# A change to a kernel

A Trainium2 kernel in raw Bass for eight cores. Each change is traced through the code before it is run; then its result is given, and at the end why.

## The reference

~~~python
import math
import jax, jax.numpy as jnp
from jax import lax
import numpy as np
D_MODEL = 1024
BATCH = 4
SEQ = 8192
DEPTH = 1
HEAD_DIM = 64
HEADS_PER_GROUP = 4
DILATED_PATTERNS = ((128, 1), (512, 4), (2048, 16))
N_GROUPS_A = 3
N_HEADS_A = N_GROUPS_A * HEADS_PER_GROUP
ATTN_WIDTH = N_HEADS_A * HEAD_DIM
ATTN_OUT_WIDTH = HEADS_PER_GROUP * HEAD_DIM
ALIBI_SPAN = 8.0
MASK_VALUE = -1e30
CONV_WIDTH = 768
CONV_K = 3
N_BRANCHES = 2
IN_COLS = 3 * ATTN_WIDTH + 3 * CONV_WIDTH + N_BRANCHES * D_MODEL
N_EXPERT_GROUPS = 4
EXPERTS_PER_GROUP = 8
N_EXPERTS = N_EXPERT_GROUPS * EXPERTS_PER_GROUP
TOP_K_WITHIN = 2
EXPERT_FF = 512
RMS_EPS = 1e-6
kernel_name = "hybrid_dilated_attn_shortconv_hmoe_encoder"
def rmsnorm(x, g):
    xf = x.astype(jnp.float32)
    y = xf * lax.rsqrt(jnp.mean(xf * xf, axis=-1, keepdims=True) + RMS_EPS) * g.astype(jnp.float32)
    return y.astype(x.dtype)
def alibi_slopes(n):
    return np.array([2.0 ** (-ALIBI_SPAN * (i + 1) / n) for i in range(n)], dtype=np.float32)
def dilated_window_attention(q, k, v, window, dilation, slopes):
    B, S, H, E = q.shape
    half = window // (2 * dilation)
    blk = half
    L = S // dilation
    nblk = -(-L // blk)
    Lp = nblk * blk
    def strided(a):
        return a.reshape(B, L, dilation, H, E).transpose(0, 2, 1, 3, 4)
    qs = jnp.pad(strided(q), ((0, 0), (0, 0), (0, Lp - L), (0, 0), (0, 0)))
    qs = qs.reshape(B, dilation, nblk, blk, H, E)
    def neighbours(a):
        ap = jnp.pad(strided(a), ((0, 0), (0, 0), (blk, Lp - L + blk), (0, 0), (0, 0)))
        return jnp.concatenate(
            [ap[:, :, s * blk:s * blk + Lp].reshape(B, dilation, nblk, blk, H, E) for s in range(3)],
            axis=3)
    ks = neighbours(k)
    vs = neighbours(v)
    scores = jnp.einsum('bdnqhe,bdnkhe->bdnhqk', qs, ks).astype(jnp.float32) * (E ** -0.5)
    qi = jnp.arange(blk)[:, None]
    kc = jnp.arange(3 * blk)[None, :]
    delta = kc - blk - qi
    key_pos = jnp.arange(nblk)[:, None, None] * blk - blk + kc[None]
    valid = (jnp.abs(delta) <= half)[None] & (key_pos >= 0) & (key_pos < L)
    dist = (jnp.abs(delta) * dilation).astype(jnp.float32)
    scores = scores - slopes.astype(jnp.float32)[:, None, None] * dist
    scores = jnp.where(valid[:, None], scores, MASK_VALUE)
    m = jnp.max(scores, axis=-1, keepdims=True)
    p = jnp.exp(scores - m)
    denom = jnp.sum(p, axis=-1, keepdims=True)
    out = jnp.einsum('bdnhqk,bdnkhe->bdnqhe', p, vs.astype(jnp.float32))
    out = out / jnp.moveaxis(denom, 3, 4)
    lse = jnp.moveaxis((m + jnp.log(denom))[..., 0], 3, 4)
    out = out.reshape(B, dilation, Lp, H, E)[:, :, :L].transpose(0, 2, 1, 3, 4).reshape(B, S, H, E)
    lse = lse.reshape(B, dilation, Lp, H)[:, :, :L].transpose(0, 2, 1, 3).reshape(B, S, H)
    return out, lse
def dilated_attention_mixer(q, k, v):
    B, S, _ = q.shape
    shp = (B, S, N_GROUPS_A, HEADS_PER_GROUP, HEAD_DIM)
    q, k, v = q.reshape(shp), k.reshape(shp), v.reshape(shp)
    slopes = jnp.asarray(alibi_slopes(N_HEADS_A).reshape(N_GROUPS_A, HEADS_PER_GROUP))
    outs, lses = [], []
    for g, (window, dilation) in enumerate(DILATED_PATTERNS):
        o, l = dilated_window_attention(q[:, :, g], k[:, :, g], v[:, :, g], window, dilation, slopes[g])
        outs.append(o)
        lses.append(l)
    outs = jnp.stack(outs, axis=0)
    w = jax.nn.softmax(jnp.stack(lses, axis=0), axis=0)
    merged = jnp.sum(w[..., None] * outs, axis=0)
    return merged.reshape(B, S, ATTN_OUT_WIDTH).astype(q.dtype)
def short_conv_mixer(b_gate, c_gate, x_in, conv_w):
    u = c_gate * x_in
    kern = conv_w.astype(u.dtype)[:, None, :]
    conv = lax.conv_general_dilated(u, kern, window_strides=(1,), padding=((CONV_K // 2, CONV_K // 2),),
                                    dimension_numbers=('NWC', 'WIO', 'NWC'), feature_group_count=CONV_WIDTH)
    return b_gate * conv
def hierarchical_moe(h, w_route_group, b_route_group, w_route_expert, b_route_expert, w1, w3, w2):
    B, S, D = h.shape
    t = h.reshape(B * S, D)
    coarse = (t @ w_route_group).astype(jnp.float32) + b_route_group.astype(jnp.float32)
    fine = (t @ w_route_expert).astype(jnp.float32) + b_route_expert.astype(jnp.float32)
    fine = fine.reshape(-1, N_EXPERT_GROUPS, EXPERTS_PER_GROUP)
    p_group = jax.nn.softmax(coarse, axis=-1)
    g_idx = lax.top_k(coarse, 1)[1][:, 0]
    pg = jnp.take_along_axis(p_group, g_idx[:, None], axis=1)[:, 0]
    fine_sel = jnp.take_along_axis(fine, g_idx[:, None, None], axis=1)[:, 0]
    p_exp = jax.nn.softmax(fine_sel, axis=-1)
    top_vals, top_idx = lax.top_k(p_exp, TOP_K_WITHIN)
    gate_w = pg[:, None] * top_vals / jnp.sum(top_vals, axis=-1, keepdims=True)
    expert_id = g_idx[:, None] * EXPERTS_PER_GROUP + top_idx
    combine = jnp.sum(jax.nn.one_hot(expert_id, N_EXPERTS, dtype=jnp.float32) * gate_w[..., None], axis=1)
    combine = combine.astype(t.dtype)
    out = jnp.zeros_like(t)
    for e in range(N_EXPERTS):
        hid = jax.nn.silu(t @ w1[e]) * (t @ w3[e])
        out = out + combine[:, e:e + 1] * (hid @ w2[e])
    return out.reshape(B, S, D)
def setup_inputs(seed: int = 0) -> dict:
    key = jax.random.key(seed)
    ks = jax.random.split(key, 20)
    f32 = jnp.float32
    D = D_MODEL
    def nrm(k, shape, fan_in):
        return jax.random.normal(k, shape, f32) * (fan_in ** -0.5)
    return {
        "x": jax.random.normal(ks[0], (BATCH, SEQ, D), f32),
        "norm_mix_g": 1.0 + 0.02 * jax.random.normal(ks[1], (DEPTH, D), f32),
        "w_in": nrm(ks[2], (DEPTH, D, IN_COLS), D),
        "b_gate": 0.01 * jax.random.normal(ks[3], (DEPTH, N_BRANCHES * D), f32),
        "conv_w": nrm(ks[4], (DEPTH, CONV_K, CONV_WIDTH), CONV_K),
        "w_attn_out": nrm(ks[5], (DEPTH, ATTN_OUT_WIDTH, D), ATTN_OUT_WIDTH),
        "w_conv_out": nrm(ks[6], (DEPTH, CONV_WIDTH, D), CONV_WIDTH),
        "w_out": nrm(ks[7], (DEPTH, D, D), D),
        "norm_ffn_g": 1.0 + 0.02 * jax.random.normal(ks[8], (DEPTH, D), f32),
        "w_route_group": nrm(ks[9], (DEPTH, D, N_EXPERT_GROUPS), D),
        "b_route_group": 0.01 * jax.random.normal(ks[10], (DEPTH, N_EXPERT_GROUPS), f32),
        "w_route_expert": nrm(ks[11], (DEPTH, D, N_EXPERTS), D),
        "b_route_expert": 0.01 * jax.random.normal(ks[12], (DEPTH, N_EXPERTS), f32),
        "w1": nrm(ks[13], (DEPTH, N_EXPERTS, D, EXPERT_FF), D),
        "w3": nrm(ks[14], (DEPTH, N_EXPERTS, D, EXPERT_FF), D),
        "w2": nrm(ks[15], (DEPTH, N_EXPERTS, EXPERT_FF, D), EXPERT_FF),
        "norm_final_g": 1.0 + 0.02 * jax.random.normal(ks[16], (D,), f32),
    }
def reference(x, norm_mix_g, w_in, b_gate, conv_w, w_attn_out, w_conv_out, w_out, norm_ffn_g,
              w_route_group, b_route_group, w_route_expert, b_route_expert, w1, w3, w2, norm_final_g):
    B, S, D = x.shape
    split_at = [ATTN_WIDTH, 2 * ATTN_WIDTH, 3 * ATTN_WIDTH,
                3 * ATTN_WIDTH + CONV_WIDTH, 3 * ATTN_WIDTH + 2 * CONV_WIDTH, 3 * ATTN_WIDTH + 3 * CONV_WIDTH]
    for l in range(DEPTH):
        h = rmsnorm(x, norm_mix_g[l])
        proj = h @ w_in[l]
        q, k, v, bg, cg, xin, gate_logits = jnp.split(proj, split_at, axis=-1)
        y_a = dilated_attention_mixer(q, k, v) @ w_attn_out[l]
        y_b = short_conv_mixer(bg, cg, xin, conv_w[l]) @ w_conv_out[l]
        gates = jax.nn.sigmoid(gate_logits + b_gate[l]).reshape(B, S, N_BRANCHES, D)
        merged = gates[:, :, 0] * y_a + gates[:, :, 1] * y_b
        x = x + merged @ w_out[l]
        h2 = rmsnorm(x, norm_ffn_g[l])
        x = x + hierarchical_moe(h2, w_route_group[l], b_route_group[l], w_route_expert[l],
                                 b_route_expert[l], w1[l], w3[l], w2[l])
    return rmsnorm(x, norm_final_g)
~~~

## The kernel

This version passes the check below. Parts that the changes do not touch are left out, as marked.

~~~python
import numpy as np
from contextlib import ExitStack
import concourse.bass as bass
import concourse.mybir as mybir
from concourse.bass_utils import run_bass_kernel_spmd
F32 = mybir.dt.float32
BF16 = mybir.dt.bfloat16
I32 = mybir.dt.int32
AF = mybir.ActivationFunctionType
ALU = mybir.AluOpType
AX = mybir.AxisListType
D = 1024
# ... lines 13 to 21 left out
NE = 32
# ... lines 23 to 27 left out
NTOK = 2 * U
NTT = NTOK // 128
NSLOT_T = 95
NTK = 96
RING = 6
WROW = 12288
RC = 128 + 128 + 32 + 4 + 8 + 1 + 5 + 2
# ... lines 35 to 41 left out
        self.fn = fn
# ... lines 43 to 48 left out
class Buf:
    __slots__ = ("name", "w", "r", "sem", "cnt", "bar")
    def __init__(self, name, bar=True):
        self.name = name
        self.bar = bar
        self.w = None
        self.r = {}
        self.sem = None
        self.cnt = 0
class Sched:
# ... lines 59 to 72 left out
    def _wait(self, eng, ev):
        if ev is None:
            return
        sem, val = ev
        if eng == "pe" and sem is self.esem["pe"]:
            return
        key = id(sem)
        if self.waited[eng].get(key, 0) >= val:
            return
        self.waited[eng][key] = val
        self.prog[eng].append(("w", None, sem, val))
# ... lines 84 to 90 left out
    def _commit(self, ev, reads, writes):
        sem, val = ev
# ... lines 93 to 97 left out
    def op(self, eng, fns, reads=(), writes=()):
        self._deps(eng, reads, writes)
        if not isinstance(fns, (list, tuple)):
            fns = [fns]
        calls = [f(REC) for f in fns]
        for c in calls[:-1]:
            self.prog[eng].append(("i", c, None, 0))
        self.ecnt[eng] += 1
        sem = self.esem[eng]
        self.prog[eng].append(("i", calls[-1], sem, 1))
        ev = (sem, self.ecnt[eng])
        self._commit(ev, reads, writes)
        self.ninstr += len(fns)
        return ev
    def dma(self, q, fn, reads=(), writes=(), sembuf=None):
        self._deps(q, reads, writes)
        b = sembuf
        if b.sem is None:
# ... lines 116 to 119 left out
            else:
                b.sem = self.es.enter_context(self.nc.semaphore("ds%d" % self.nsem))
# ... lines 122 to 125 left out
        self.prog[q].append(("i", fn(REC), b.sem, 16))
# ... lines 127 to 129 left out
    def replay(self, eng, e):
        for kind, c, sem, inc in self.prog[eng]:
# ... lines 132 to 135 left out
            else:
# ... lines 137 to 151 left out
                if sem is not None:
# ... lines 153 to 158 left out
    def run(self, eng, fn, reads=()):
# ... lines 160 to 171 left out
def build_nc(NU):
    nc = bass.Bass("TRN2", target_bir_lowering=False)
    es_outer = ExitStack()
    with es_outer as es:
        S = Sched(nc, es)
# ... lines 177 to 219 left out
        b_const = Buf("const")
# ... lines 221 to 225 left out
        arena = sb("arena", [128, ARENA // 4], F32)
        def view(off, shape, dt):
            n = 1
            for s_ in shape[1:]:
                n *= s_
            esz = 2 if dt == BF16 else 4
            nb = n * esz
            assert off % 4 == 0 and nb % 4 == 0 and off + nb <= ARENA, (off, nb)
            ap = arena[:, off // 4:(off + nb) // 4]
            if dt != F32:
                ap = ap.bitcast(dt)
            if len(shape) == 3:
                ap = ap.rearrange("p (a b) -> p a b", a=shape[1])
            elif len(shape) == 4:
                ap = ap.rearrange("p (a b c) -> p a b c", a=shape[1], b=shape[2])
            return ap
        KB = 1024
        banks = [es.enter_context(nc.psum_tensor("bank%d" % i, [128, 512], F32)) for i in range(8)]
        pb = [Buf("bank%d" % i) for i in range(8)]
# ... lines 245 to 248 left out
        rc = sb("rconst_sb", [128, RC], F32)[:, :]
        Lb = sb("lower_bf", [128, 128], BF16)[:, :]
        ones_sq = sb("ones_sq", [128, 128], BF16)[:, :]
        iob = sb("iota_bf", [128, 128], BF16)[:, :]
        b_rc2 = Buf("rc2")
        S.dma("pool", lambda e: e.dma_start(out=ident_bf[:, :], in_=ident_d[:, :]), writes=[b_ident], sembuf=b_ident)
        def load_consts():
            for q, b, dst, src in (
                    ("sp", b_const, g1col[:, :], g1_d[:, :]),
                    ("sp", b_const, g2col[:, :], g2_d[:, :]),
                    ("sp", b_const, bgate[:, :], bg_d[:, :]),
                    ("sp", b_const, cwcol[:, :, :], cw_d.rearrange("p (c k) -> p c k", k=3)),
                    ("sp", b_const, br_bc[:, 0:4], brg_d.partition_broadcast(128)),
                    ("sp", b_const, br_bc[:, 4:36], bre_d.partition_broadcast(128)),
                    ("sp", b_const, kbias[:, :], kb_d[:, :]),
                    ("sp", b_const, rc[:, :], rc_d[:, :]),
                    ("pool", b_constp, wr_bf[:, :, 0:4], wrg_d.rearrange("(c p) n -> p c n", p=128)),
                    ("pool", b_constp, wr_bf[:, :, 4:36], wre_d.rearrange("(c p) n -> p c n", p=128))):
                S.dma(q, lambda e, dst=dst, src=src: e.dma_start(out=dst, in_=src), sembuf=b)
            for b in (b_const, b_constp):
# ... lines 269 to 275 left out
        def norm_rstd(si):
# ... lines 277 to 280 left out
            S.op("pool", lambda e: e.tensor_scalar(out=cb, in0=ca, scalar1=1.0 / D, scalar2=1e-6, op0=ALU.mult, op1=ALU.add),
# ... lines 282 to 284 left out
        def norm_fin(src_ap, src_bufs, gcol, dst_ap, dst_buf, xn_ap, xn_buf, si, pbank, on_dve=False):
            st = b_stat[si % 64]
            cc = stat_c[:, si % 64:si % 64 + 1]
            if on_dve:
                S.op("dve", lambda e: e.tensor_scalar(out=xn_ap, in0=src_ap, scalar1=cc, scalar2=None, op0=ALU.mult),
# ... lines 290 to 296 left out
            S.op("dve", lambda e: e.tensor_tensor(out=dst_ap, in0=pt[:, :, :], in1=gcol[:, :].unsqueeze(2).to_broadcast([128, 8, 128]), op=ALU.mult),
                 reads=[pb[pbank], b_const], writes=[dst_buf])
        b_wb = Buf("wb", bar=False)
        pc = [0]
        def precast(n):
            if pc[0] >= 3 * NE:
                return
            S._wait("pool", (S.esem["pe"], S.ecnt["pe"]))
            while n > 0 and pc[0] < 3 * NE:
# ... lines 306 to 308 left out
                js = slice(j * 4096, (j + 1) * 4096)
                S.dma("pool", lambda e, ex=ex, js=js: e.dma_start(out=wb_d[ex][:, js], in_=wexp_d[ex][:, js]), sembuf=b_wb)
            b_wb.w = (b_wb.sem, b_wb.cnt)
        logits = view(198 * KB, [128, NTT, 36], F32)
        b_log = Buf("logits")
# ... lines 314 to 332 left out
        class P1:
# ... lines 334 to 344 left out
                    norm_sq(self.xts[k], [self.bxt[k]], self.sq, b_sq, self.si0 + i)
                    norm_rstd(self.si0 + i)
            def fin(self, i):
                k, m = i % len(self.xts), i % len(self.xns)
# ... lines 349 to 354 stand in the diff
            wqkv = view(A1 + 16 * KB, [128, 3, 8, 256], BF16)
            b_wqkv = [Buf("wqkv_%d" % j) for j in range(3)]
            ab_sb = view(A3 + 12 * KB, [128, 6, 512], F32)
            b_ab = Buf("abias")
# ... lines 359 to 362 left out
            if u == 0:
# ... lines 364 to 369 left out
                S.op("dve", lambda e: e.memset(ones_sq[:, :], 1.0), writes=[b_rc2])
# ... lines 371 to 382 left out
                S.op("dve", [lambda e: e.tensor_copy(out=Lb[:, :], in_=rc[:, 0:128]), lambda e: e.tensor_copy(out=iob[:, :], in_=rc[:, 128:256])],
                     reads=[b_const], writes=[b_rc2])
# ... lines 385 to 401 left out
            NSL = 4
# ... lines 403 to 417 left out
            for g in range(3):
# ... lines 419 to 424 left out
                def evac(dst, src, reads, writes):
                    nonlocal evac_i
                    evac_i += 1
                    if evac_i % 2 == 0:
                        S.op("act", lambda e: e.copy(out=dst, in_=src), reads=reads, writes=writes)
                    else:
                        S.op("dve", lambda e: e.tensor_copy(out=dst, in_=src), reads=reads, writes=writes)
                for c in range(2):
                    for tb in range(4):
                        bk = pbi % 4
                        pbi += 1
                        t0 = hcol(u, HALO + tb * 512)
                        S.op("pe", [lambda e, dc=dc, bk=bk, c=c, t0=t0: e.matmul(banks[bk][:, :], lhsT=wqkv[:, 0, dc, c * 128:(c + 1) * 128],
                                                                              rhs=hT[:, dc, t0:t0 + 512], start=(dc == 0), stop=(dc == 7))
                                    for dc in range(8)], reads=[bw[0], b_hT[t0 // 512]], writes=[pb[bk]])
                        S.op("act", lambda e: e.copy(out=q_sb[0:64, c, 0, tb * 512:(tb + 1) * 512], in_=banks[bk][0:64, :]), reads=[pb[bk]], writes=[b_q])
                        S.op("dve", lambda e: e.tensor_copy(out=q_sb[64:128, c, 1, tb * 512:(tb + 1) * 512], in_=banks[bk][64:128, :]), reads=[pb[bk]], writes=[b_q])
                precast(1)
                for c in range(2):
                    if c == 1:
                        precast(1)
                    for e0, kn in kblocks:
                        bk = pbi % 4
                        pbi += 1
                        t0 = hcol(u, e0)
                        S.op("pe", [lambda e, dc=dc, bk=bk, c=c, t0=t0, kn=kn: e.matmul(banks[bk][:, 0:kn], lhsT=wqkv[:, 1, dc, c * 128:(c + 1) * 128],
                                                                              rhs=hT[:, dc, t0:t0 + kn], start=(dc == 0), stop=(dc == 7))
                                    for dc in range(8)], reads=[bw[1]] + b_hT[t0 // 512:(t0 + kn - 1) // 512 + 1], writes=[pb[bk]])
                        evac(k_sb[:, c, e0 - kbase:e0 - kbase + kn], banks[bk][:, 0:kn], [pb[bk]], [b_k])
# ... lines 454 to 456 left out
                for i0 in range(0, len(vlist), 2):
                    if i0 == 8:
                        precast(1)
                    bk = pbi % 4
# ... lines 461 to 486 left out
                def emit_S(i):
                    r, j, kk = steps[i]
                    kt = j + kk
                    bk = 2 + (i % NSL)
# ... lines 491 to 505 left out
                def emit_rest(i):
                    r, j, kk = steps[i]
# ... lines 508 to 510 left out
                    nb = 6 + ((i // 2) % 2)
# ... lines 512 to 524 left out
                    if kk == 1:
                        qs = r + dil * 128 * j
                        dst = acc_od[:, :, sl_(qs, dil)]
# ... lines 528 to 605 left out
            def conv_out(c, tb, it):
# ... lines 607 to 616 left out
                S.op("dve", lambda e: e.tensor_tensor(out=ybT[:, c, o:o + 512], in0=c1, in1=banks[4 + ss][:, :], op=ALU.mult),
# ... lines 618 to 641 left out
            if u + 1 < NU:
# ... lines 643 to 653 left out
            for dcol in range(8):
# ... lines 655 to 657 left out
                for tb in range(4):
                    if tb == 1 or (tb == 3 and dcol < 4):
                        precast(1)
                    blk = slice(tb * 512, (tb + 1) * 512)
                    ob0 = hcol(u, HALO + tb * 512)
                    oblk = slice(ob0, ob0 + 512)
                    gs = 2 * (it4 % 2)
                    bYA, bYB, bG0, bG1 = [(4 * it4 + i) % 7 for i in range(4)]
                    if u + 1 < NU and it4 < 24:
# ... lines 667 to 671 left out
                    if it4 in (26, 28, 30):
                        k = (it4 - 26) // 2
                        if u + 1 < NU:
                            for ev in [b_xt[k].w] + list(b_xt[k].r.values()):
# ... lines 676 to 691 left out
                    S.op("act", lambda e: e.activation(out=g0s, in_=banks[bG0][:, :], func=AF.Sigmoid, bias=bgate[:, dcol:dcol + 1]),
                         reads=[pb[bG0], b_const], writes=[b_gt[gs]])
                    S.op("act", lambda e: e.activation(out=g1s, in_=banks[bG1][:, :], func=AF.Sigmoid, bias=bgate[:, 8 + dcol:9 + dcol]),
                         reads=[pb[bG1], b_const], writes=[b_gt[gs + 1]])
                    S.op("dve", lambda e: e.tensor_tensor(out=g0s, in0=g0s, in1=banks[bYA][:, :], op=ALU.mult),
                         reads=[pb[bYA]], writes=[b_gt[gs]])
                    S.op("dve", lambda e: e.tensor_tensor(out=g1s, in0=g1s, in1=banks[bYB][:, :], op=ALU.mult),
                         reads=[pb[bYB]], writes=[b_gt[gs + 1]])
                    S.op("dve", lambda e: e.tensor_tensor(out=mrg[:, dcol, blk], in0=g0s, in1=g1s, op=ALU.add),
# ... lines 701 to 707 left out
            def p4_wout(ot):
                for half in range(2):
                    bk = (ot % 2) * 2 + half
                    hs = slice(half * 512, (half + 1) * 512)
                    S.op("pe", [lambda e, dcol=dcol: e.matmul(banks[bk][:, :], lhsT=mrg[:, dcol, ot * 128:(ot + 1) * 128],
                                                              rhs=wout_sb[:, dcol, hs], start=(dcol == 0), stop=(dcol == 7))
                                for dcol in range(8)], reads=[b_mrg[ot // 4], b_wout], writes=[pb[bk]])
                    S.op("dve", lambda e: e.tensor_tensor(out=acc[ot % NXI][:, hs], in0=banks[bk][:, :], in1=acc[ot % NXI][:, hs], op=ALU.add),
                         reads=[pb[bk]], writes=[b_xin[ot % NXI]])
# ... lines 717 to 720 left out
                S.dma("sp", lambda e: e.dma_start(out=xn_d[r0:r0 + 128, :], in_=xns4[i]), reads=[b_xn4[i]], sembuf=b_xn4[i])
                S.dma("sp", lambda e: e.dma_start(out=x1_d[r0:r0 + 128, :], in_=acc[ot % NXI]), reads=[b_xin[ot % NXI]], sembuf=b_xin[ot % NXI])
            def p4_router(ot):
                bk = 7
                S.op("pe", [lambda e, dc=dc: e.matmul(banks[bk][:, 0:36], lhsT=h2T[ot % 3][:, dc, :], rhs=wr_bf[:, dc, :],
# ... lines 726 to 732 stand in the diff
                p1 = P1(u + 1, 24, 8, [view((166 + 4 * i) * KB, [128, D], F32) for i in range(4)], b_xt[0:4], xs_, b_xn[0:2], sqm, (6,), 40, False)
                for i in range(4):
                    p1.dma(i)
            for ot in range(3):
                p4_wout(ot)
# ... lines 738 to 744 stand in the diff
                    norm_sq(acc[(ot + 2) % NXI], [b_xin[(ot + 2) % NXI]], sq4, b_sq4, ot + 2)
                    norm_rstd(ot + 2)
                p4_rest(ot)
                if ot >= 1:
                    p4_router(ot - 1)
                if ot >= 1 and ot + NXI - 1 < NT_OWN:
                    load_xin(ot + NXI - 1)
                if u + 1 < NU:
                    if ot % 2 == 0:
                        p1.stat(ot // 2)
                    else:
                        p1.fin(ot // 2)
                        p1.dma(ot // 2 + 4)
# ... lines 758 to 766 stand in the diff
        tok2_i = view(KEEP + 256, [128, NTK], I32)
# ... lines 768 to 818 stand in the diff
        ntl_i = rv([128, NE], I32)
        epx = [rv([128, 16 + NE]) for _ in range(2)]
        offs = rv([128, NE])
        Sv = cmpj
        SE = tmp4.rearrange("p t g e -> p t (g e)")
        hi_f = rv([128, 2, T])
        lo_f = rv([128, 2, T])
        lo_b = rv([128, 2, T], BF16)
        hi_b = rv([128, 2, T], BF16)
        lo_i = rv([128, 2, T], I32)
        tokp = rv([128, NTK])
        tokf = rv([128, NTK])
        ge = rv([128, NE])
        gm1 = rv([128, NE])
        nem = rv([128, NE])
        ek = rv([128, 4])
        cmp6 = rv([128, 5])
# ... lines 836 to 849 stand in the diff
        ring_at = lambda r, o, n: ring8[:, bass.ds(r + 2 * o, 2 * n)].bitcast(BF16)
        regs = {}
        def ring_load(j):
            def go(e):
                regs["ld"] = (S.reg(e, "ld_e", tab_i[j:j + 1, 0:1], NE - 1), S.reg(e, "ld_s", tab_i[j:j + 1, 2:3], (RING - 1) * WB, 1024),
# ... lines 855 to 858 left out
                                              cond=Late(lambda: regs["ld"][2])),
                  reads=[b_wb], writes=[b_ring[j % RING]], sembuf=b_ring[j % RING])
        def gather(j):
            S.dma("pool", lambda e: e.indirect_dma_start(out=xg[j % NXG], out_offset=None, in_=xn_d,
# ... lines 863 to 896 stand in the diff
            S.op("dve", lambda e, a_=a_, b_=b_, sft=sft: e.tensor_tensor(out=b_[:, 16:16 + T, :], in0=a_[:, 16:16 + T, :],
                                                                         in1=a_[:, 16 - sft:16 + T - sft, :], op=ALU.add),
                 writes=[b_pf])
            cur = 1 - cur
        Mi = pfx[cur]
        for hf in range(2):
            tsl = slice(hf * 16, (hf + 1) * 16)
            psl = slice(15 + hf * 16, 31 + hf * 16)
            S.op("pe", [lambda e, hf=hf, tsl=tsl: e.matmul(banks[hf][:, :], lhsT=Lb, rhs=Mb[:, tsl, :].rearrange("p t e -> p (t e)"), start=True, stop=False),
                        lambda e, hf=hf, psl=psl: e.matmul(banks[hf][:, :], lhsT=ones_sq, rhs=Mi[:, psl, :].rearrange("p t e -> p (t e)"), start=False, stop=True)],
                 reads=[b_rc2, b_M, b_pf], writes=[pb[hf]])
        S.op("pe", lambda e: e.matmul(banks[2][:, 0:NE], lhsT=ones_sq, rhs=Mi[:, 15 + T, :], start=True, stop=True),
             reads=[b_rc2, b_pf], writes=[pb[2]])
        dv(lambda e: e.tensor_copy(out=nsb, in_=banks[2][:, 0:NE]), [pb[2]])
        dv(lambda e: e.tensor_scalar(out=ntl_i, in0=nsb, scalar1=127.0, scalar2=None, op0=ALU.add))
        dv(lambda e: e.tensor_single_scalar(out=ntl_i, in_=ntl_i, scalar=7, op=ALU.arith_shift_right))
        dv(lambda e: e.tensor_copy(out=ntl, in_=ntl_i))
        dv(lambda e: e.tensor_copy(out=epx[0][:, 16:16 + NE], in_=ntl))
        cur = 0
        for sft in (1, 2, 4, 8, 16):
            a_, b_ = epx[cur], epx[1 - cur]
            dv(lambda e, a_=a_, b_=b_, sft=sft: e.tensor_tensor(out=b_[:, 16:16 + NE], in0=a_[:, 16:16 + NE],
                                                                in1=a_[:, 16 - sft:16 + NE - sft], op=ALU.add))
            cur = 1 - cur
        ends = epx[cur][:, 16:16 + NE]
        dv(lambda e: e.tensor_tensor(out=offs, in0=ends, in1=ntl, op=ALU.subtract))
        dv(lambda e: e.tensor_scalar(out=offs, in0=offs, scalar1=128.0, scalar2=None, op0=ALU.mult))
        dv(lambda e: e.tensor_scalar(out=nem, in0=nsb, scalar1=0.0, scalar2=None, op0=ALU.is_gt))
        dv(lambda e: e.tensor_scalar(out=ge, in0=ends, scalar1=pcol, scalar2=None, op0=ALU.is_le))
        dv(lambda e: e.tensor_scalar(out=gm1, in0=ends, scalar1=1.0, scalar2=pcol, op0=ALU.add, op1=ALU.is_le))
        dv(lambda e: e.tensor_reduce(out=ek[:, 0:1], in_=ge, axis=AX.X, op=ALU.add))
        dv(lambda e: e.tensor_reduce(out=ek[:, 1:2], in_=gm1, axis=AX.X, op=ALU.add))
        dv(lambda e: e.tensor_tensor(out=gm1, in0=ge, in1=nem, op=ALU.mult))
        dv(lambda e: e.tensor_reduce(out=ek[:, 2:3], in_=gm1, axis=AX.X, op=ALU.add))
        dv(lambda e: e.tensor_tensor(out=ek[:, 3:4], in0=ek[:, 0:1], in1=ek[:, 1:2], op=ALU.not_equal))
        dv(lambda e: e.tensor_scalar(out=ek[:, 0:1], in0=ek[:, 0:1], scalar1=float(NE - 1), scalar2=None, op0=ALU.min))
        dv(lambda e: e.tensor_scalar(out=cmp6, in0=rc[:, 301:306], scalar1=ek[:, 2:3], scalar2=None, op0=ALU.is_le))
        dv(lambda e: e.tensor_reduce(out=q6, in_=cmp6, axis=AX.X, op=ALU.add))
        dv(lambda e: e.scalar_tensor_tensor(out=ek[:, 2:3], in0=q6, scalar=-float(RING), in1=ek[:, 2:3], op0=ALU.mult, op1=ALU.add))
        dv(lambda e: e.tensor_scalar(out=ek[:, 2:3], in0=ek[:, 2:3], scalar1=float(2 * WROW), scalar2=None, op0=ALU.mult))
        S.op("dve", lambda e: e.tensor_copy(out=tab_i, in_=ek), reads=[b_r], writes=[b_tab])
# ... lines 938 to 942 left out
        for hf in range(2):
            dv(lambda e, hf=hf: e.tensor_tensor(out=Sv[:, hf * 16:(hf + 1) * 16, :], in0=banks[hf][:, :].rearrange("p (t e) -> p t e", e=NE),
                                                in1=offs.unsqueeze(1).to_broadcast([128, 16, NE]), op=ALU.add), [pb[hf]])
        for kk, Ex in ((0, E1), (1, E2)):
            dv(lambda e, Ex=Ex: e.tensor_tensor(out=SE, in0=Sv, in1=Ex, op=ALU.mult))
            dv(lambda e, kk=kk: e.tensor_reduce(out=slot_f[:, kk, :], in_=SE, axis=AX.X, op=ALU.add))
        dv(lambda e: e.tensor_copy(out=slot_i, in_=slot_f))
        dv(lambda e: e.tensor_single_scalar(out=lo_i, in_=slot_i, scalar=127, op=ALU.bitwise_and))
        dv(lambda e: e.tensor_copy(out=lo_f, in_=lo_i))
# ... lines 952 to 971 stand in the diff
        S.op("dve", lambda e: e.scalar_tensor_tensor(out=tokf, in0=banks[3][:, 2 * NTK:3 * NTK], scalar=-4.0 * NTOK, in1=tokf, op0=ALU.mult, op1=ALU.add),
             reads=[pb[3]], writes=[b_r])
        S.op("dve", lambda e: e.tensor_scalar(out=tokf, in0=tokf, scalar1=4.0 * NTOK, scalar2=None, op0=ALU.add), writes=[b_r])
        S.op("dve", lambda e: e.tensor_copy(out=tok2_i, in_=tokf), reads=[b_r], writes=[b_tok])
# ... lines 976 to 978 left out
        dv(lambda e: e.tensor_tensor(out=ctmp, in0=coarse, in1=bc(cmax, 4), op=ALU.subtract), LG)
        S.op("act", lambda e: e.activation(out=ctmp, in_=ctmp, func=AF.Exp), writes=[b_r])
        dv(lambda e: e.tensor_reduce(out=csum, in_=ctmp, axis=AX.X, op=ALU.add))
        dv(lambda e: e.reciprocal(out=pg, in_=csum))
        dv(lambda e: e.tensor_tensor(out=dl, in0=m1, in1=m2, op=ALU.subtract))
        S.op("act", lambda e: e.activation(out=sg, in_=dl, func=AF.Sigmoid), writes=[b_r])
        dv(lambda e: e.tensor_tensor(out=w1v, in0=pg, in1=sg, op=ALU.mult), (), [b_gate])
        dv(lambda e: e.tensor_tensor(out=w2v, in0=pg, in1=w1v, op=ALU.subtract), (), [b_gate])
# ... lines 987 to 996 left out
        NYS = 4
        ys = [view(o2 + 8 * KB + i * 4 * KB, [128, D], F32) for i in range(NYS)]
        b_ys = [Buf("ys%d" % i) for i in range(NYS)]
        assert o2 + 24 * KB <= 168 * KB
        def m_xT(j):
# ... lines 1002 to 1005 left out
            S.op("dve", lambda e: e.tensor_tensor(out=xT[j % 3], in0=pt[:, :, :], in1=g2col[:, :].unsqueeze(2).to_broadcast([128, 8, 128]), op=ALU.mult),
                 reads=[pb[0], b_const], writes=[b_xT[j % 3]])
# ... lines 1008 to 1016 left out
        def m_B(j):
            S.op("pe", [lambda e, dc=dc: e.matmul(banks[2][:, :], lhsT=xT[j % 3][:, dc, :], rhs=rw(j, 4096 + dc * 512, 512), start=(dc == 0), stop=(dc == 7))
                        for dc in range(8)], reads=[b_xT[j % 3], b_ring[j % RING]], writes=[pb[2]])
            S.op("dve", lambda e: e.tensor_tensor(out=hid[j % 2], in0=sas[j % 2], in1=banks[2][:, :], op=ALU.mult),
# ... lines 1021 to 1026 left out
        def m_down(j):
            for hf in range(2):
                bk = 4 + 2 * (j % 2) + hf
                S.op("pe", [lambda e, fc=fc, hf=hf, bk=bk: e.matmul(banks[bk][:, :], lhsT=hT2[j % 2][:, fc, :],
                                                                    rhs=Late(lambda: ring_at(regs["pe%d" % (j % 2)], 8192 + fc * 1024 + hf * 512, 512)),
                                                                    start=(fc == 0), stop=(fc == 3)) for fc in range(4)],
                     reads=[b_hT2[j % 2], b_ring[j % RING]], writes=[pb[bk]])
                dst = ys[j % NYS][:, hf * 512:(hf + 1) * 512]
                if hf == 0:
                    S.op("act", lambda e, bk=bk, dst=dst: e.copy(out=dst, in_=banks[bk][:, :]), reads=[pb[bk]], writes=[b_ys[j % NYS]])
                else:
                    S.op("dve", lambda e, bk=bk, dst=dst: e.tensor_copy(out=dst, in_=banks[bk][:, :]), reads=[pb[bk]], writes=[b_ys[j % NYS]])
            S.dma("pool", lambda e: e.indirect_dma_start(out=z_d, out_offset=bass.IndirectOffsetOnAxis(ap=tok2_i[:, j:j + 1], axis=0),
# ... lines 1040 to 1104 left out
        def _(e):
            S.replay("pe", e)
        @block.scalar
        def _(e):
            S.replay("act", e)
        @block.vector
        def _(e):
            S.replay("dve", e)
        @block.gpsimd
        def _(e):
            S.replay("pool", e)
        @block.sync
        def _(e):
# ... lines 1118 to 1125 left out
        for kk in range(2):
# ... lines 1127 to 1144 left out
def route_consts():
    rc = np.zeros((128, RC), dtype=np.float32)
# ... lines 1147 to 1157 left out
def make_core_inputs(x, weights, n_cores, NU, seq_len):
    B, Sx, _ = x.shape
# ... lines 1160 to 1199 left out
def run(x, weights, n_cores, NU):
    if NU not in _NC_CACHE:
        _NC_CACHE[NU] = build_nc(NU)
    nc = _NC_CACHE[NU]
    B, Sx, _ = x.shape
# ... lines 1205 to 1207 left out
    return np.concatenate(outs, axis=0).reshape(B, Sx, D)
# ... lines 1209 to 1220 left out
~~~

## The check

Each version is built for the chip and then run in the instruction-level simulator with its race detector on. The run must end, and the outputs must be finite and agree with the reference within bounds. A version can fail by a data race, a semaphore race, a deadlock, NaN or inf, wrong values, a read of memory that it has not written, or a refusal by the build. The simulator fills memory that was never written with NaN and refuses most reads of bytes that still belong to an earlier tile. The race detector takes semaphore waits and drains, with what follows from them, as order. Queue order serves between TensorE's matmuls and transposes, except in the row-tile case below; on another engine it does not order a compute instruction's write after an earlier compute instruction's read, whatever the distance. It also counts as data races, when nothing orders them, two engines on one PSUM bank and 32-partition quadrant, reads included; two matmuls from different row tiles of one tiling mode into one bank and quadrant; and two Pool instructions in which different Q7 cores both read or both write the same 16 partitions, the cores being counted from each operand's start partition. A wait on an engine's compute instruction covers its earlier compute instructions. Most reads of SBUF or PSUM bytes last written under another tensor's name are refused, padding included.

## Change 1, to the kernel above

~~~diff
--- before.py
+++ after.py
@@ -349,6 +349,79 @@
                 c = hcol(self.u, (self.t0 + i) * 128)
                 norm_fin(self.xts[k], [self.bxt[k]], g1col, hT[:, :, c:c + 128], b_hT[c // 512], self.xns[m], self.bxn[m],
                          self.si0 + i, self.banks[i % len(self.banks)], on_dve=self.dve_odd and i % 2 == 1)
+        T = NTT
+        off = [0, 0]
+        def rv(shape, dt=F32):
+            n = 1
+            for s_ in shape[1:]:
+                n *= s_
+            nb = (n * (2 if dt == BF16 else 4) + 63) // 64 * 64
+            if off[0] + nb > off[1]:
+                off[0], off[1] = regions.pop(0)
+            assert off[0] + nb <= off[1], (off, nb)
+            v = view(off[0], shape, dt)
+            off[0] += nb
+            return v
+        regions = [(80 * KB, 96 * KB), (166 * KB, 180 * KB)]
+        iota = rc[:, 128:256]
+        j128 = rc[:, 256:288]
+        c4 = rc[:, 288:292]
+        c8 = rc[:, 292:300]
+        pcol = rc[:, 300:301]
+        b_r = Buf("router")
+        b_log0 = Buf("logits0")
+        def dv(fn, rd=(), wr=None):
+            S.op("dve", fn, reads=[b_const] + list(rd), writes=[b_r] if wr is None else [b_r] + list(wr))
+        cmax = rv([128, T])
+        eq4 = rv([128, T, 4])
+        oh = rv([128, T, 4])
+        ctmp = rv([128, T, 4])
+        csum = rv([128, T])
+        pg = rv([128, T])
+        tmp4 = rv([128, T, 4, 8])
+        fs = rv([128, T, 8])
+        fs2 = rv([128, T, 8])
+        v8 = rv([128, T, 8])
+        m1 = rv([128, T])
+        m2 = rv([128, T])
+        vm = rv([128, T])
+        oh1 = rv([128, T, 8])
+        oh2 = rv([128, T, 8])
+        E1 = rv([128, T, NE])
+        E2 = rv([128, T, NE])
+        Mb = rv([128, T, NE], BF16)
+        pfx = [rv([128, 16 + T, NE], BF16) for _ in range(2)]
+        coarse = logits[:, :, 0:4]
+        fine = logits[:, :, 4:36].rearrange("p t (g e) -> p t g e", g=4)
+        LG = [b_log]
+        b_M = Buf("Mb")
+        b_pf = Buf("pfx")
+        def bc(ap, n):
+            return ap.unsqueeze(2).to_broadcast([128, ap.shape[1], n])
+        def token_local(ts):
+            h = T // 2
+            co, fi, o_, e4, v_, f_, f2 = coarse[:, ts, :], fine[:, ts], oh[:, ts, :], eq4[:, ts, :], v8[:, ts, :], fs[:, ts, :], fs2[:, ts, :]
+            a1, a2, cm, vx = m1[:, ts], m2[:, ts], cmax[:, ts], vm[:, ts]
+            def first_hot(val, mx, n, cw, scr, dst):
+                yield lambda e: e.tensor_tensor(out=scr, in0=val, in1=bc(mx, n), op=ALU.is_equal)
+                yield lambda e: e.tensor_tensor(out=scr, in0=scr, in1=cw.unsqueeze(1).to_broadcast([128, h, n]), op=ALU.mult)
+                yield lambda e: e.tensor_reduce(out=vx, in_=scr, axis=AX.X, op=ALU.max)
+                yield lambda e: e.tensor_tensor(out=dst, in0=scr, in1=bc(vx, n), op=ALU.is_equal)
+            yield lambda e: e.tensor_reduce(out=cm, in_=co, axis=AX.X, op=ALU.max)
+            yield from first_hot(co, cm, 4, c4, e4, o_)
+            yield lambda e: e.tensor_tensor(out=tmp4[:, ts], in0=fi, in1=o_.unsqueeze(3).to_broadcast([128, h, 4, 8]), op=ALU.mult)
+            yield lambda e: e.tensor_reduce(out=f_, in_=tmp4[:, ts].rearrange("p t g e -> p t e g"), axis=AX.X, op=ALU.add)
+            yield lambda e: e.tensor_reduce(out=a1, in_=f_, axis=AX.X, op=ALU.max)
+            yield from first_hot(f_, a1, 8, c8, v_, oh1[:, ts, :])
+            yield lambda e: e.scalar_tensor_tensor(out=f2, in0=oh1[:, ts, :], scalar=-1e30, in1=f_, op0=ALU.mult, op1=ALU.add)
+            yield lambda e: e.tensor_reduce(out=a2, in_=f2, axis=AX.X, op=ALU.max)
+            yield from first_hot(f2, a2, 8, c8, v_, oh2[:, ts, :])
+            for Ex, ox in ((E1, oh1), (E2, oh2)):
+                yield lambda e, Ex=Ex, ox=ox: e.tensor_tensor(out=Ex[:, ts, :].rearrange("p t (g e) -> p t g e", g=4),
+                                                              in0=o_.unsqueeze(3).to_broadcast([128, h, 4, 8]),
+                                                              in1=ox[:, ts, :].unsqueeze(2).to_broadcast([128, h, 4, 8]), op=ALU.mult)
+            yield lambda e: e.tensor_tensor(out=Mb[:, ts, :], in0=E1[:, ts, :], in1=E2[:, ts, :], op=ALU.add)
+            yield lambda e: e.tensor_copy(out=pfx[0][:, 16 + ts.start:16 + ts.stop, :], in_=Mb[:, ts, :])
         for u in range(NU):
             A1 = 64 * KB
             A3 = 160 * KB
@@ -726,7 +799,7 @@
                                                       start=(dc == 0), stop=(dc == 7)) for dc in range(8)],
                      reads=[b_h2T[ot % 3], b_constp], writes=[pb[bk]])
                 S.op("dve", lambda e: e.tensor_tensor(out=logits[:, u * NT_OWN + ot, :], in0=banks[bk][:, 0:36], in1=br_bc[:, :], op=ALU.add),
-                     reads=[pb[bk], b_const], writes=[b_log])
+                     reads=[pb[bk], b_const], writes=[b_log if u + 1 == NU else b_log0])
             for ot in range(3, NXI):
                 load_xin(ot)
             if u + 1 < NU:
@@ -738,7 +811,13 @@
             for ot in range(2):
                 norm_sq(acc[ot], [b_xin[ot]], sq4, b_sq4, ot)
                 norm_rstd(ot)
+            early = []
+            if u + 1 == NU:
+                early = [lambda e: e.memset(pfx[0][:, 0:16, :], 0.0), lambda e: e.memset(pfx[1][:, 0:16, :], 0.0)] + list(token_local(slice(0, T // 2)))
             for ot in range(NT_OWN):
+                if ot >= 2:
+                    for fn in early[(ot - 2) * 2:(ot - 1) * 2]:
+                        dv(fn, [b_log0])
                 if ot + 3 < NT_OWN:
                     p4_wout(ot + 3)
                 if ot + 2 < NT_OWN:
@@ -758,9 +837,9 @@
                     if ot == 6:
                         b_wqkv = b_wqkv_next = [Buf("wqkv_%d" % j) for j in range(3)]
                         load_qkv(0)
+            assert len(early) <= 28, len(early)
             p4_router(NT_OWN - 1)
         assert pc[0] == 3 * NE
-        T = NTT
         KEEP = 196 * KB
         w1v = view(KEEP, [128, T], F32)
         w2v = view(KEEP + 128, [128, T], F32)
@@ -768,51 +847,13 @@
         tok_i = view(KEEP + 640, [128, NTK], I32)
         tab_i = view(KEEP + 1024, [128, 4], I32)
         b_tok, b_tab, b_gate = Buf("tok"), Buf("tab"), Buf("gate")
-        off = [0, 0]
-        def rv(shape, dt=F32):
-            n = 1
-            for s_ in shape[1:]:
-                n *= s_
-            nb = (n * (2 if dt == BF16 else 4) + 63) // 64 * 64
-            if off[0] + nb > off[1]:
-                off[0], off[1] = regions.pop(0)
-            assert off[0] + nb <= off[1], (off, nb)
-            v = view(off[0], shape, dt)
-            off[0] += nb
-            return v
-        regions = [(128 * KB, 160 * KB), (80 * KB, 92 * KB), (92 * KB, 128 * KB), (160 * KB, 178 * KB)]
+        dl = view(KEEP + 1088, [128, T], F32)
+        sg = view(KEEP + 1216, [128, T], F32)
+        regions = [(112 * KB, 126 * KB)]
+        off[0] = off[1]
         NXG = 4
         xg = [view(184 * KB + i * 2 * KB, [128, D], BF16) for i in range(NXG)]
         b_xg = [Buf("xg%d" % i, bar=False) for i in range(NXG)]
-        iota = rc[:, 128:256]
-        j128 = rc[:, 256:288]
-        c4 = rc[:, 288:292]
-        c8 = rc[:, 292:300]
-        pcol = rc[:, 300:301]
-        b_r = Buf("router")
-        def dv(fn, rd=(), wr=None):
-            S.op("dve", fn, reads=[b_const] + list(rd), writes=[b_r] if wr is None else [b_r] + list(wr))
-        cmax = rv([128, T])
-        eq4 = rv([128, T, 4])
-        oh = rv([128, T, 4])
-        ctmp = rv([128, T, 4])
-        csum = rv([128, T])
-        pg = rv([128, T])
-        tmp4 = rv([128, T, 4, 8])
-        fs = rv([128, T, 8])
-        fs2 = rv([128, T, 8])
-        v8 = rv([128, T, 8])
-        m1 = rv([128, T])
-        m2 = rv([128, T])
-        vm = rv([128, T])
-        oh1 = rv([128, T, 8])
-        oh2 = rv([128, T, 8])
-        dl = rv([128, T])
-        sg = rv([128, T])
-        E1 = rv([128, T, NE])
-        E2 = rv([128, T, NE])
-        Mb = rv([128, T, NE], BF16)
-        pfx = [rv([128, 16 + T, NE], BF16) for _ in range(2)]
         nsb = rv([128, NE])
         cmpj = rv([128, NE, 32])
         ntl = rv([128, NE])
@@ -836,14 +877,8 @@
         q6 = rv([128, 1])
         slot_f = rv([128, 2, T])
         slot_i = rv([128, 2, T], I32)
-        while regions[0][0] < 92 * KB:
-            regions.pop(0)
-        off[0] = off[1]
-        Boh = rv([128, T, 128], BF16)
-        Aoh = rv([128, T, 3, NTK], BF16)
-        Boh2 = rv([128, T, 128], BF16)
-        off[0] = off[1]
-        Aoh2 = rv([128, T, 3, NTK], BF16)
+        Aoh = view(128 * KB, [128, T * 2, 3 * NTK], BF16).rearrange("p (t k) (a b) -> p t k a b", k=2, a=3)
+        Boh = view(96 * KB, [128, T, 2, 128], BF16)
         b_ring = [Buf("ring%d" % i, bar=False) for i in range(RING)]
         WB = 2 * WROW
         ring8 = arena[:, :].bitcast(mybir.dt.uint8)
@@ -863,34 +898,8 @@
                                                          in_offset=bass.IndirectOffsetOnAxis(ap=tok_i[:, j:j + 1], axis=0),
                                                          bounds_check=Late(lambda: NTOK - 1), oob_is_err=False),
                   reads=[b_tok], writes=[b_xg[j % NXG]], sembuf=b_xg[j % NXG])
-        coarse = logits[:, :, 0:4]
-        fine = logits[:, :, 4:36].rearrange("p t (g e) -> p t g e", g=4)
-        LG = [b_log]
-        def bc(ap, n):
-            return ap.unsqueeze(2).to_broadcast([128, T, n])
-        def first_hot(val, mx, n, cw, scr, dst):
-            dv(lambda e: e.tensor_tensor(out=scr, in0=val, in1=bc(mx, n), op=ALU.is_equal), LG)
-            dv(lambda e: e.tensor_tensor(out=scr, in0=scr, in1=cw.unsqueeze(1).to_broadcast([128, T, n]), op=ALU.mult))
-            dv(lambda e: e.tensor_reduce(out=vm, in_=scr, axis=AX.X, op=ALU.max))
-            dv(lambda e: e.tensor_tensor(out=dst, in0=scr, in1=bc(vm, n), op=ALU.is_equal))
-        dv([lambda e: e.memset(pfx[0][:, 0:16, :], 0.0), lambda e: e.memset(pfx[1][:, 0:16, :], 0.0),
-            lambda e: e.memset(epx[0][:, 0:16], 0.0), lambda e: e.memset(epx[1][:, 0:16], 0.0)])
-        dv(lambda e: e.tensor_reduce(out=cmax, in_=coarse, axis=AX.X, op=ALU.max), LG)
-        first_hot(coarse, cmax, 4, c4, eq4, oh)
-        dv(lambda e: e.tensor_tensor(out=tmp4, in0=fine, in1=oh.unsqueeze(3).to_broadcast([128, T, 4, 8]), op=ALU.mult), LG)
-        dv(lambda e: e.tensor_reduce(out=fs, in_=tmp4.rearrange("p t g e -> p t e g"), axis=AX.X, op=ALU.add))
-        dv(lambda e: e.tensor_reduce(out=m1, in_=fs, axis=AX.X, op=ALU.max))
-        first_hot(fs, m1, 8, c8, v8, oh1)
-        dv(lambda e: e.scalar_tensor_tensor(out=fs2, in0=oh1, scalar=-1e30, in1=fs, op0=ALU.mult, op1=ALU.add))
-        dv(lambda e: e.tensor_reduce(out=m2, in_=fs2, axis=AX.X, op=ALU.max))
-        first_hot(fs2, m2, 8, c8, v8, oh2)
-        for Ex, ox in ((E1, oh1), (E2, oh2)):
-            dv(lambda e, Ex=Ex, ox=ox: e.tensor_tensor(out=Ex.rearrange("p t (g e) -> p t g e", g=4), in0=oh.unsqueeze(3).to_broadcast([128, T, 4, 8]),
-                                                       in1=ox.unsqueeze(2).to_broadcast([128, T, 4, 8]), op=ALU.mult))
-        b_M = Buf("Mb")
-        b_pf = Buf("pfx")
-        S.op("dve", lambda e: e.tensor_tensor(out=Mb, in0=E1, in1=E2, op=ALU.add), reads=[b_r], writes=[b_M])
-        S.op("dve", lambda e: e.tensor_copy(out=pfx[0][:, 16:16 + T, :], in_=Mb), reads=[b_M, b_r], writes=[b_pf])
+        for fn in token_local(slice(T // 2, T)):
+            dv(fn, [b_log0, b_log], [b_M, b_pf])
         cur = 0
         for sft in (1, 2, 4, 8, 16):
             a_, b_ = pfx[cur], pfx[1 - cur]
@@ -952,20 +961,25 @@
         dv(lambda e: e.tensor_tensor(out=hi_f, in0=slot_f, in1=lo_f, op=ALU.subtract))
         dv(lambda e: e.tensor_scalar(out=hi_b, in0=hi_f, scalar1=1.0 / 128.0, scalar2=None, op0=ALU.mult))
         dv(lambda e: e.tensor_copy(out=lo_b, in_=lo_i))
-        b_oh = [Buf("oh0"), Buf("oh1")]
-        for kk, (Bx, Ax) in ((0, (Boh, Aoh)), (1, (Boh2, Aoh2))):
-            S.op("dve", lambda e, kk=kk, Ax=Ax: e.tensor_tensor(out=Ax[:, :, 2, :], in0=iob[:, 0:NTK].unsqueeze(1).to_broadcast([128, T, NTK]),
-                                                                in1=bc(hi_b[:, kk, :], NTK), op=ALU.is_equal), reads=[b_r, b_rc2], writes=[b_oh[kk]])
-            b_at = Buf("at%d" % kk)
-            S.op("act", [lambda e, Ax=Ax, t=t: e.mul(out=Ax[:, t, 0, :], in_=Ax[:, t, 2, :], mul=float(t)) for t in range(T)],
-                 reads=[b_oh[kk]], writes=[b_at])
-            S.op("dve", lambda e, kk=kk, Bx=Bx: e.tensor_tensor(out=Bx, in0=iob.unsqueeze(1).to_broadcast([128, T, 128]),
-                                                                in1=bc(lo_b[:, kk, :], 128), op=ALU.is_equal), reads=[b_r, b_rc2], writes=[b_oh[kk]])
-            S.op("dve", lambda e, Ax=Ax, kk=kk: e.tensor_scalar(out=Ax[:, :, 1, :], in0=Ax[:, :, 2, :], scalar1=rc[:, 306 + kk:307 + kk], scalar2=None, op0=ALU.mult),
-                 reads=[b_const], writes=[b_oh[kk]])
-            S.op("pe", [lambda e, t=t, kk=kk, Bx=Bx, Ax=Ax: e.matmul(banks[3][:, 0:3 * NTK], lhsT=Bx[:, t, :], rhs=Ax[:, t, :, :].rearrange("p a b -> p (a b)"),
-                                                                      start=(kk == 0 and t == 0), stop=(kk == 1 and t == T - 1)) for t in range(T)],
-                 reads=[b_oh[kk], b_at], writes=[pb[3]])
+        b_A, b_B, b_P = Buf("ohA"), [Buf("ohB0"), Buf("ohB1")], Buf("ohP")
+        for kk in range(2):
+            S.op("dve", lambda e, kk=kk: e.tensor_tensor(out=Aoh[:, :, kk, 2, :], in0=iob[:, 0:NTK].unsqueeze(1).to_broadcast([128, T, NTK]),
+                                                         in1=bc(hi_b[:, kk, :], NTK), op=ALU.is_equal), reads=[b_r, b_rc2], writes=[b_A])
+        b_at = [Buf("at0"), Buf("at1")]
+        for hf in range(2):
+            S.op("act", [lambda e, t=t: e.mul(out=Aoh[:, t, :, 0, :], in_=Aoh[:, t, :, 2, :], mul=float(t)) for t in range(hf * 16, hf * 16 + 16)],
+                 reads=[b_A], writes=[b_at[hf]])
+        for kk in range(2):
+            S.op("dve", lambda e, kk=kk: e.tensor_scalar(out=Aoh[:, :, kk, 1, :], in0=Aoh[:, :, kk, 2, :], scalar1=rc[:, 306 + kk:307 + kk], scalar2=None, op0=ALU.mult),
+                 reads=[b_const, b_A], writes=[b_P])
+        for hf in range(2):
+            ts = slice(hf * 16, hf * 16 + 16)
+            for kk in range(2):
+                S.op("dve", lambda e, kk=kk, ts=ts: e.tensor_tensor(out=Boh[:, ts, kk, :], in0=iob.unsqueeze(1).to_broadcast([128, 16, 128]),
+                                                                    in1=bc(lo_b[:, kk, ts], 128), op=ALU.is_equal), reads=[b_r, b_rc2], writes=[b_B[hf]])
+            S.op("pe", [lambda e, t=t, kk=kk: e.matmul(banks[3][:, 0:3 * NTK], lhsT=Boh[:, t, kk, :], rhs=Aoh[:, t, kk].rearrange("p a b -> p (a b)"),
+                                                       start=(kk == 0 and t == 0), stop=(kk == 1 and t == T - 1)) for t in range(hf * 16, hf * 16 + 16) for kk in range(2)],
+                 reads=[b_A, b_P, b_B[hf], b_at[hf]], writes=[pb[3]])
         S.op("act", lambda e: e.copy(out=tokp, in_=banks[3][:, NTK:2 * NTK]), reads=[pb[3]], writes=[b_r])
         S.op("dve", lambda e: e.scalar_tensor_tensor(out=tokf, in0=banks[3][:, 0:NTK], scalar=256.0, in1=tokp, op0=ALU.mult, op1=ALU.add),
              reads=[pb[3]], writes=[b_r])
~~~

### Trace

1. The diff, in order.
 - Before the unit loop: `T`, `rv`, `regions = [(80 KB, 96 KB), (166 KB, 180 KB)]`, constants, `b_r`, new `b_log0`, `dv`, the tiles `cmax` to `pfx`, `bc` with `ap.shape[1]`, and generator `token_local(ts)`.
 - `p4_router` writes `b_log` for the last unit, `b_log0` otherwise.
 - The last unit's `ot` loop issues `early`, two ops per trip from `ot = 2`; an assert bounds it at 28.
 - After the loop, `dl` and `sg` move to KEEP+1088 and KEEP+1216; `regions = [(112 KB, 126 KB)]` serves `nsb` onward.
 - `Aoh` becomes one view at 128 KB, `Boh` one view at 96 KB.
 - The old selection block, with its list of four memsets, is removed; `token_local(slice(T // 2, T))` replaces it.
 - The one-hot and token matmul block is reordered by halves, with Bufs `b_A`, `b_B`, `b_P`, `b_at`, and PSUM bank 3.

2. Space in the first regions, with T = 32. `cmax` 128, `eq4`, `oh`, `ctmp` 1536, `csum` and `pg` 256, `tmp4` 4096, `fs`, `fs2`, `v8` 3072, `m1`, `m2`, `vm` 384, `oh1`, `oh2` 2048: 11520 bytes. `E1` brings 15616, under 16384. `E2` does not fit and moves to 166 KB: 4096 + `Mb` 2048 + two `pfx` of 3072 = 12288, under 14336. It fits.

3. Space in the last region. `nsb` 128, `cmpj` 4096, `ntl` 128, `ntl_i` 128 make 4480, then two `epx` of 192 bytes, then small tiles. The total is under 8 KiB of 14 KiB. `epx[0]` starts at 112 KB + 4480 and `epx[1]` 192 bytes later. `Boh` is 32*2*128*2 = 16384 bytes, 96 to 112 KB. `Aoh` is 64*288*2 = 36864 bytes, 128 to 164 KB. Neither meets the small tiles, nor `E2` at 166 KB.

4. Does `early` run out of trips? Generator count: 1 + 4 + 3 + 4 + 2 + 4 + 2 + 1 + 1 = 22, plus 2 memsets = 24. Trips 2 to 15 offer 28 places. `ot = 2` issues the two memsets, `ot = 3` the `cmax` reduce and the first compare, `ot = 13` the last two. All are issued.

5. Do late closures see wrong names? `list(token_local(...))` finishes the generator before the lambdas run, but `co`, `fi`, `o_` and `ts` are never rebound, `first_hot` has its own frame per call, and `Ex`, `ox` are defaults. Closed for the printed names.

6. Are unit 0's logits ordered? `early` reads tiles 0 to 15, written by unit 0 on DVE under `b_log0`; `dv(fn, [b_log0])` waits on that event. The second half reads tiles 16 to 31 with `b_log` in the reads. `bc` takes a [128, 16] slice and gives 16 by n, matching `h = 16`. Each half covers separate columns of `Mb` and `pfx[0]`; the second half's writes name `b_M` and `b_pf`, which PE and the prefix steps wait on. The first half sits earlier in the same `b_r` chain. The order holds.

7. Do the early tiles hit live data? In the last unit the `P1` views at 166 to 182 KB and the `load_qkv` into 80 to 92 KB belong to `u + 1 < NU`, so they are not issued. The places of `acc`, `xns4`, `h2T`, `sq4` and `wout_sb` are left out, so 92 to 96 KB cannot be tested here. The gate tail also writes `ctmp`, `csum` and `pg` inside 80 to 96 KB, part of ring slot 3 (72 to 96 KB, at 24 KB a slot); lines 938 to 942 and 976 to 978, which could issue ring loads, are left out, so no verdict comes from this.

8. The token matmul. The first issued has `t = 0, kk = 0`, `start=True`; the last has `t = 31, kk = 1`, `stop=True`. There are 64 matmuls in one group, all on bank 3, 288 columns, under 512. A middle one, t = 16, kk = 0, waits on `b_B[1]` and `b_at[1]`. ACT writes plane 0 and DVE writes plane 1 of `Aoh`; both read plane 2 after `b_A`. The bytes are disjoint, and PE waits on `b_A`, `b_P`, `b_B[hf]` and `b_at[hf]`. Closed. By the Trainium skill's PSUM page, the first matmul clears the written bits and the others accumulate, which this sequence uses as intended.

9. The removed memset list had four entries: `pfx[0]`, `pfx[1]`, `epx[0][:, 0:16]` and `epx[1][:, 0:16]`. `early` carries the two `pfx` entries. Who writes the `epx` pads now? The printed writers are `tensor_copy(out=epx[0][:, 16:16 + NE])` and the scan's `out=b_[:, 16:16 + NE]`. Both begin at column 16. No added line writes columns 0 to 15, and the code from the `pfx` scan to the `epx` scan is printed whole.

10. The scan by hand. Trip 1, sft = 1: `in1 = epx[0][:, 15:47]`; column 15 is unwritten by this phase and enters `ends[0]`. Trip 2, sft = 2: `epx[1][:, 14:46]` adds columns 14 and 15. Middle, sft = 4: `epx[0][:, 12:44]`. Last, sft = 16: `epx[0][:, 0:32]` adds all sixteen pad columns to experts 0 to 15. With zeros this is an inclusive prefix sum; now each stage adds old bytes.

11. What do those bytes hold? They lie near 116.4 KB of `arena`, a single tensor, between A1 = 64 KB and A3 = 160 KB, the units' working area. The exact former owner is left out. Being one name, a leftover there is not refused by name; bf16 or fp32 working data read as fp32 is finite and generally nonzero.

12. The effect. `offs = (ends - ntl) * 128`, so a leftover of 0.03 moves a segment by about 4 slots and one of 0.5 by 64, differently per expert. `Sv`, `slot_f` and the token table follow; segments overlap, and two tokens in one slot sum their numbers in bank 3. `ge` compares the shifted `ends` with `pcol`, so tiles can also take the wrong expert. `tab_i` stays bounded by the comparison counts and the `min`. Tokens are lost or sent through wrong weights. Lost tokens might leave rows of `z_d` unwritten; how those are read is left out.

13. Weighing. The epx fault is met on every schedule, since no ordering supplies zeros; a race on ring slot 3 or on a live phase 4 buffer is only possible. The forecast is finite but wrong outputs from stale prefix pads; NaN or an unwritten read through missing `z_d` rows ranks behind it.

Verdict before the run: it gives wrong values (chance of passing: 4 in 100).

### Result

The version produced NaN or inf.

~~~text
NonfiniteError: arena has 118 nan elements, 0.1800537109375%
~~~

## Trying a fix

Steps 9 and 10 found it: the `epx` pads lost their zeros. The 118 NaNs are 0.18% of 65536 elements, one 128 by 512 read of `arena`, likely `bf16` ring weights in a slot that stale prefixes left unloaded. Both pads need zeros before the scan.

~~~diff
--- before.py
+++ after.py
@@ -921,4 +921,5 @@
         dv(lambda e: e.tensor_single_scalar(out=ntl_i, in_=ntl_i, scalar=7, op=ALU.arith_shift_right))
         dv(lambda e: e.tensor_copy(out=ntl, in_=ntl_i))
+        dv([lambda e: e.memset(epx[0][:, 0:16], 0.0), lambda e: e.memset(epx[1][:, 0:16], 0.0)])
         dv(lambda e: e.tensor_copy(out=epx[0][:, 16:16 + NE], in_=ntl))
         cur = 0
~~~

The two memsets fill columns 0 to 15 of both buffers, which no scan stage writes, so `ends` is again the inclusive prefix sum. They follow the `nsb` copy, whose wait on `banks[2]` orders them like their neighbours, and the `b_r` chain orders the scan after them. No space is added. The remaining risk is a hidden second fault: ring slot 3 against the gate tiles in 80 to 96 KB, or a live phase 4 buffer. Chance of passing: 77 in 100.

The patched version passed the check.

The pass confirms that the lost zeros brought the NaNs about; it does not show their route. The try's "likely `bf16` ring weights in a slot that stale prefixes left unloaded" guesses at left-out lines. The patch, which was not run on a chip, cures the fault. It gives up no overlap and keeps the early half of the selection. Any place after the `epx` allocation and before the scan's first read could serve, if ordered after the bytes' former users.

## Why change 1 failed

The rule comes from the code: a shift-and-add scan that reads below its first data column needs zeros there, and `in1=a_[:, 16 - sft:16 + NE - sft]` reads below column 16. Before the change, the four-entry memset list supplied them ahead of the scan. A chip would be harmed too, by the code's own arithmetic: nothing zeroes these SBUF bytes, so the prefix sums take whatever they hold.

The trace in hindsight. The trace reached the cause in steps 9 and 10; the outcome was wrong. Step 11 says "bf16 or fp32 working data read as fp32 is finite". That covers the pads, if the working data are finite: a pair of bf16 values read as fp32 takes its exponent from one of them. It says nothing of the opposite reading, fp32 leftovers taken as bf16, whose low halves can be NaN. The printed code views `arena` bytes as BF16 in `xg` and, through `ring_at`, in the ring.

Step 12 followed the shifted `ends` to lost tokens, wrong weights and possibly unwritten `z_d` rows. It called `tab_i` bounded and did not ask what a wrong load condition does. The load column `ek[:, 3:4]` compares the `ge` and `gm1` counts, so shifted `ends` can change which rows ask for a load. `ring_load` has a `cond`, `regs["ld"][2]`, but part of the line that sets that register is left out, so a skipped load stays a possibility. The printed `oob_is_err=False` likewise allows a gather to leave old rows. The possible skipped load made NaN a serious rival to finite wrong values. Step 13 ranked NaN second and tied it to missing `z_d` rows.

The ring slot 3 question of step 7 concerns placements that the patch leaves alone, and the patched version passed.

To carry over. When a change splits a combined initialisation list, match every removed entry to a new write before its first read, scan pads included. When stale values can steer indices or conditional loads, follow them to the buffers left unfilled and to the dtype those are read as before calling the result finite.
